# Unit orders as module constants, an optional PSUM-seeded tail, and the start of the first cast-DMA weight tiles in the planned projection/MLP stream

A Trainium2 kernel in Tile, reviewed for correctness before it was run.

## The reference

~~~python
import math
import jax, jax.numpy as jnp
from jax import lax
import numpy as np
D_MODEL = 2048
BATCH = 1
SEQ = 256
DEPTH = 2
MIX_WIDTH = D_MODEL
GLA_HEADS = 8
GLA_DV = (MIX_WIDTH // 2) // GLA_HEADS
GLA_DK = GLA_DV // 2
GLA_GATE_RANK = 16
GLA_GATE_TAU = 16.0
GLA_CHUNK = 64
SB_HEADS = 8
SB_DH = (MIX_WIDTH // 2) // SB_HEADS
SB_BLOCK = 128
D_FF = 4 * D_MODEL
EPS = 1e-6
COL_SIZES = (
    GLA_HEADS * GLA_DK,
    GLA_HEADS * GLA_DK,
    GLA_HEADS * GLA_DV,
    GLA_HEADS * GLA_DV,
    GLA_GATE_RANK,
    SB_HEADS * SB_DH,
    SB_HEADS * SB_DH,
    SB_HEADS * SB_DH,
)
D_IN = sum(COL_SIZES)
COL_SPLITS = tuple(int(v) for v in np.cumsum(COL_SIZES)[:-1])
kernel_name = "hybrid_gla_stickbreaking_parallel_heads"
def rms_norm(x, g):
    xf = x.astype(jnp.float32)
    y = xf * lax.rsqrt(jnp.mean(xf * xf, axis=-1, keepdims=True) + EPS)
    return (y * g.astype(jnp.float32)).astype(x.dtype)
def split_heads(t, n_heads):
    b, s, _ = t.shape
    return t.reshape(b, s, n_heads, -1).transpose(0, 2, 1, 3)
def gla_chunked(q, k, v, log_a):
    b_, h_, t_, dk = q.shape
    dv = v.shape[-1]
    n = t_ // GLA_CHUNK
    f32 = jnp.float32
    q = q.astype(f32).reshape(b_, h_, n, GLA_CHUNK, dk) * (dk ** -0.5)
    k = k.astype(f32).reshape(b_, h_, n, GLA_CHUNK, dk)
    v = v.astype(f32).reshape(b_, h_, n, GLA_CHUNK, dv)
    g = log_a.astype(f32).reshape(b_, h_, n, GLA_CHUNK, dk)
    bcum = jnp.cumsum(g, axis=3)
    b_last = bcum[:, :, :, -1:, :]
    q_e = q * jnp.exp(bcum)
    k_e = k * jnp.exp(-bcum)
    causal = jnp.tril(jnp.ones((GLA_CHUNK, GLA_CHUNK), dtype=bool))
    scores = jnp.einsum('bhncd,bhnsd->bhncs', q_e, k_e)
    scores = jnp.where(causal, scores, 0.0)
    o_intra = jnp.einsum('bhncs,bhnse->bhnce', scores, v)
    k_dec = k * jnp.exp(b_last - bcum)
    u = jnp.einsum('bhncd,bhnce->bhnde', k_dec, v)
    decay = jnp.exp(b_last[:, :, :, 0, :])
    def step(state, inp):
        d, uu = inp
        return d[..., None] * state + uu, state
    s0 = jnp.zeros((b_, h_, dk, dv), f32)
    _, s_prev = lax.scan(step, s0, (jnp.moveaxis(decay, 2, 0), jnp.moveaxis(u, 2, 0)))
    s_prev = jnp.moveaxis(s_prev, 0, 2)
    o_inter = jnp.einsum('bhncd,bhnde->bhnce', q_e, s_prev)
    return (o_intra + o_inter).reshape(b_, h_, t_, dv)
def stick_breaking_attention(q, k, v):
    b_, h_, t_, d = q.shape
    n_blocks = t_ // SB_BLOCK
    qf = q.astype(jnp.float32)
    kf = k.astype(jnp.float32)
    vf = v.astype(jnp.float32)
    scale = 1.0 / math.sqrt(d)
    key_pos = jnp.arange(t_)
    def one_block(i):
        start = i * SB_BLOCK
        qb = lax.dynamic_slice_in_dim(qf, start, SB_BLOCK, axis=2)
        z = jnp.einsum('bhqd,bhkd->bhqk', qb, kf) * scale
        q_pos = start + jnp.arange(SB_BLOCK)
        mask = key_pos[None, :] < q_pos[:, None]
        log_beta = jax.nn.log_sigmoid(z)
        log_1m = jnp.where(mask, jax.nn.log_sigmoid(-z), 0.0)
        suffix = lax.cumsum(log_1m, axis=3, reverse=True) - log_1m
        a = jnp.where(mask, jnp.exp(log_beta + suffix), 0.0)
        return jnp.einsum('bhqk,bhkd->bhqd', a, vf)
    out = lax.map(one_block, jnp.arange(n_blocks))
    return jnp.moveaxis(out, 0, 2).reshape(b_, h_, t_, d)
def hybrid_layer(x, attn_norm, w_in, w_gate_up, b_gate, gla_out_norm,
                 sb_q_norm, sb_k_norm, sb_out_norm, w_o, mlp_norm, w_up, w_down):
    b_, s_, _ = x.shape
    h = rms_norm(x, attn_norm)
    proj = jnp.einsum('bsd,de->bse', h, w_in)
    g_q, g_k, g_v, g_gate, g_lr, s_q, s_k, s_v = jnp.split(proj, COL_SPLITS, axis=-1)
    gate_logits = jnp.einsum('bsr,re->bse', g_lr, w_gate_up) + b_gate
    log_a = jax.nn.log_sigmoid(gate_logits.astype(jnp.float32)) / GLA_GATE_TAU
    o_gla = gla_chunked(split_heads(g_q, GLA_HEADS), split_heads(g_k, GLA_HEADS),
                        split_heads(g_v, GLA_HEADS), split_heads(log_a, GLA_HEADS))
    o_gla = rms_norm(o_gla.transpose(0, 2, 1, 3), gla_out_norm).astype(x.dtype)
    o_gla = o_gla * jax.nn.silu(g_gate.reshape(b_, s_, GLA_HEADS, GLA_DV))
    o_gla = o_gla.reshape(b_, s_, GLA_HEADS * GLA_DV)
    sq = rms_norm(split_heads(s_q, SB_HEADS), sb_q_norm)
    sk = rms_norm(split_heads(s_k, SB_HEADS), sb_k_norm)
    o_sb = stick_breaking_attention(sq, sk, split_heads(s_v, SB_HEADS))
    o_sb = rms_norm(o_sb.transpose(0, 2, 1, 3), sb_out_norm).astype(x.dtype)
    o_sb = o_sb.reshape(b_, s_, SB_HEADS * SB_DH)
    mixed = jnp.concatenate([o_gla, o_sb], axis=-1)
    x = x + jnp.einsum('bse,ed->bsd', mixed, w_o)
    hm = rms_norm(x, mlp_norm)
    up = jnp.square(jax.nn.relu(jnp.einsum('bsd,df->bsf', hm, w_up)))
    return x + jnp.einsum('bsf,fd->bsd', up, w_down)
def setup_inputs(seed: int = 0) -> dict:
    key = jax.random.key(seed)
    ks = jax.random.split(key, 16)
    f32 = jnp.float32
    nrm = lambda k, shape, s: jax.random.normal(k, shape, f32) * s
    gain = lambda k, shape: 1.0 + 0.02 * jax.random.normal(k, shape, f32)
    return {
        "x": jax.random.normal(ks[0], (BATCH, SEQ, D_MODEL), f32),
        "attn_norm": gain(ks[1], (DEPTH, D_MODEL)),
        "w_in": nrm(ks[2], (DEPTH, D_MODEL, D_IN), D_MODEL ** -0.5),
        "w_gate_up": nrm(ks[3], (DEPTH, GLA_GATE_RANK, GLA_HEADS * GLA_DK), GLA_GATE_RANK ** -0.5),
        "b_gate": nrm(ks[4], (DEPTH, GLA_HEADS * GLA_DK), 0.1),
        "gla_out_norm": gain(ks[5], (DEPTH, GLA_DV)),
        "sb_q_norm": gain(ks[6], (DEPTH, SB_DH)),
        "sb_k_norm": gain(ks[7], (DEPTH, SB_DH)),
        "sb_out_norm": gain(ks[8], (DEPTH, SB_DH)),
        "w_o": nrm(ks[9], (DEPTH, MIX_WIDTH, D_MODEL), MIX_WIDTH ** -0.5),
        "mlp_norm": gain(ks[10], (DEPTH, D_MODEL)),
        "w_up": nrm(ks[11], (DEPTH, D_MODEL, D_FF), D_MODEL ** -0.5),
        "w_down": nrm(ks[12], (DEPTH, D_FF, D_MODEL), D_FF ** -0.5),
    }
def reference(x, attn_norm, w_in, w_gate_up, b_gate, gla_out_norm, sb_q_norm,
              sb_k_norm, sb_out_norm, w_o, mlp_norm, w_up, w_down):
    for l in range(DEPTH):
        x = hybrid_layer(x, attn_norm[l], w_in[l], w_gate_up[l], b_gate[l], gla_out_norm[l],
                         sb_q_norm[l], sb_k_norm[l], sb_out_norm[l], w_o[l],
                         mlp_norm[l], w_up[l], w_down[l])
    return x
_drawn_inputs = setup_inputs
def setup_inputs(seed=0):
    import zlib
    import numpy as np
    out = dict(_drawn_inputs(seed))
    spreads = {}
    factors = {'b_gate': 2.973,
     'gla_out_norm': 6.064,
     'sb_q_norm': 7.746,
     'sb_k_norm': 8.0,
     'sb_out_norm': 3.82}
    for name, (base, spread) in spreads.items():
        noise = np.random.default_rng([zlib.crc32(name.encode()), seed]).standard_normal(out[name].shape)
        drawn = base * np.exp(spread * noise) if base else spread * noise
        out[name] = __import__('jax').numpy.asarray(drawn.astype(out[name].dtype))
    for name, factor in factors.items():
        out[name] = (out[name] * factor).astype(out[name].dtype)
    return out
~~~

## The kernel before

This version passed the check below.

Parts that the change does not touch are left out, as marked.

~~~python
import heapq
import math
from contextlib import ExitStack, nullcontext
import concourse.bass as bass
import concourse.tile as tile
from concourse import mybir
from concourse._compat import with_exitstack
from concourse.masks import make_identity
F32 = mybir.dt.float32
F32R = mybir.dt.float32r
BF16 = mybir.dt.bfloat16
AF = mybir.ActivationFunctionType
ALU = mybir.AluOpType
AX = mybir.AxisListType
P = 128
EPS = 1e-6
WARM0, WARM1 = 8, 13
T2 = 5
FAST = (1, 3, 5, 6)
EACH = [0, 0, 1, 1, 1, 1, 2, 3, 3, 3, 3, 2, 5, 5, 5, 5, 4, 6, 6, 6, 6, 4, 7, 7], FAST, (2, 4)
FEWER = [0, 0, 1, 1, 1, 1, 2, 3, 3, 3, 3, 2, 5, 5, 4, 6, 6, 6, 6, 4, 7, 7], (1, 3, 6), (2, 4)
FAST_OF = {"sxh": (0, 1, 3, 5, 6), "sx": FAST}
TWO_WAYS = (("sxh", 0),)
MORE = [0, 0, 0, 0, 2, 1, 1, 1, 1, 2, 3, 3, 3, 3, 4, 5, 5, 5, 5, 4, 6, 6, 6, 6, 7, 7], (0, 1, 3, 5, 6), (2, 4)
OWN = {("up", 0): MORE, ("up", 0, 0): EACH}
CAST, AHEAD_BY = 3, 1
RING, LOWS, ADDS, RAWS = 5, 4, 2, 3
BIG = ("up", "down", "iv", "ik", "iq")
DEPTH = 2
D = 2048
T = 256
NT = T // P
KT = D // P
DFF = 4 * D
H = 8
DK = 64
DV = 128
CHUNK = 64
RANK = 16
GATE_TAU = 16.0
NEG = -1e30
C_GQ, C_GK, C_GV, C_GG = 0, 512, 1024, 2048
C_LR = 3072
C_SQ, C_SK, C_SV = 3088, 4112, 5136
AHEAD = {"iv": C_SV, "ik": C_SK, "iq": C_GQ}
class Plan:
    GAP = 0.06
    class Piece:
        def __init__(self, engine, length, fn, deps, lag, take, sure, give):
            self.engine, self.length, self.fn, self.lag = engine, length, fn, lag
            self.take, self.sure, self.give = take, sure, give
            self.deps = deps
            self.users = []
            self.after = []
    def __init__(self):
        self.pieces = []
    def add(self, engine, length, fn, *deps, lag=0.0, take=0, sure=0, give=0):
        flat = []
        for d in deps:
# ... lines 60 to 62 left out
    def run(self):
# ... lines 64 to 68 left out
        for p in self.pieces:
            if p.engine == "PE":
                p.due = t
                t += p.length
        wait = {p: len(p.deps) for p in self.pieces}
        topo = [p for p in self.pieces if not p.deps]
        for p in topo:
            for u in p.users:
                wait[u] -= 1
                if not wait[u]:
                    topo.append(u)
        assert len(topo) == len(self.pieces)
# ... lines 81 to 159 left out
):
    nc = tc.nc
    PSUM = bass.MemoryType.PSUM
# ... lines 163 to 166 left out
    cpool = ctx.enter_context(tc.tile_pool(name="const", bufs=1, side="right"))
    xpool = ctx.enter_context(tc.tile_pool(name="resid", bufs=1, side="right"))
    apool = ctx.enter_context(tc.tile_pool(name="acts", bufs=17))
    ppool = ctx.enter_context(tc.tile_pool(name="parts", bufs=4))
    wpool = ctx.enter_context(tc.tile_pool(name="weights", bufs=3, side="right"))
    tpool = ctx.enter_context(tc.tile_pool(name="temps", bufs=2, side="right"))
    spool = ctx.enter_context(tc.tile_pool(name="stats", bufs=6, side="right"))
    pools = {}
    scopes = {}
    def open_scope(space, **want):
# ... lines 177 to 179 left out
        for key, bufs in want.items():
            pools[key] = es.enter_context(
                tc.tile_pool(
# ... lines 183 to 187 left out
    def act_tile(dt, shape=(P, 4, T)):
        return apool.tile(list(shape), dt, tag="act", name=nm("act"))
    def ps_tile():
        return pools["ps"].tile([P, 512], F32, tag="ps", name=nm("ps"))
    def acc_tile():
        return pools["acc"].tile([P, 2, 512], F32, tag="acc", name=nm("acc"))
    MLP = ("whi5", "dlo", "sxh", "sx", "ts", "raw2", "chi", "sxk", "sxhk")
    ATT = ("wg", "ident16", "mask16", "tri", "nones", "gmask", "reset", "v4", "lr", "lrT", "ha", "hh", "hl", "hA", "on", "dec", "S", "kdz", "row", "bc", "eg")
    MANUAL = {mybir.EngineType.PE, mybir.EngineType.DVE, mybir.EngineType.Activation}
    def tmp(tag, shape, dt=F32, bufs=2):
        pool = pools["att"] if tag in ATT else pools["mlp"] if tag in MLP else tpool
        return pool.tile(list(shape), dt, tag=tag, name=nm(tag), bufs=bufs)
    def att_psum():
        open_scope("psum", acc=2, ps=4)
    def new_bank(m):
        return pools["m"].tile([P, 512], F32, tag=f"m{m}", name=nm(f"m{m}_"))
    unused = {}
    def mlp_psum(first):
        order = (1, 6, 5, 7) if first else (5, 7, 1, 6)
        open_scope("psum", m=1)
        unused.update((m, new_bank(m)) for m in (*order, 2, 4, 3, 8))
    def bank(m):
        return unused.pop(m, None) or new_bank(m)
    att_psum()
    def stat(n):
        return spool.tile([P, n], F32, tag=f"st{n}", name=nm("st"))
    def f32(ap):
        return ap.bitcast(F32)
    nc.scalar.preload_act_table_set("natural_log_exp_and_others")
    ident = cpool.tile([P, P], F32, name="ident")
# ... lines 218 to 260 left out
    NA = KT * DEPTH
    NB = NA + 4 * DEPTH
    graw = {}
    gcol = [cpool.tile([P, NA], F32, name="gcol_a"), cpool.tile([P, NB], F32, name="gcol_b")]
# ... lines 265 to 287 left out
    gqk = cpool.tile([P, DEPTH], F32, name="gqk")
# ... lines 289 to 300 left out
    xb = [xpool.tile([P, NT, 512], F32, name=f"xb{n}") for n in range(4)]
# ... lines 302 to 310 left out
    newest = {}
    def after(n, fn):
        held.append((clock[0] + n, fn))
    def tick():
# ... lines 315 to 340 left out
    class Operand:
# ... lines 342 to 344 left out
        def pair(self, i):
            self.t[i] = act_tile(F32R, (P, 2, 2, T))
            return self.t[i]
        def parts(self, k):
# ... lines 349 to 354 left out
    def forms(op, i, t, tag):
        both = (tag, i) in TWO_WAYS
        keep = tag is None or both
        e = []
        todo = []
        def sums():
            a11, a21, a12, a22 = (t[:, k, r * P : (r + 1) * P] for k in range(2) for r in range(2))
            n = 4 if keep else 3
            e.append(tmp("t2", [P, 512], bufs=T2)[:, : n * P].rearrange("p (k c) -> p k c", c=P))
            s = e[0][:, 3, :] if keep else a21
            nc.vector.tensor_tensor(e[0][:, 2, :], a21, a11, ALU.subtract)
            nc.vector.tensor_tensor(s, a21, a22, ALU.subtract)
            nc.vector.tensor_tensor(e[0][:, 0, :], a11, s, ALU.subtract)
            nc.vector.tensor_tensor(e[0][:, 1, :], a12, e[0][:, 0, :], ALU.subtract)
        def high():
            if e:
                if both:
                    op.x[i] = tmp(tag + "k", [P, 4, 2, P], F32R, bufs=1)
                elif keep:
                    op.x[i] = act_tile(F32R, (P, 4, 2, P))
                else:
                    op.x[i] = tmp(tag, [P, 3, 2, P], F32R, bufs=len(FAST))
                todo.append((op.x[i], e[0]))
            if i not in op.t:
                todo.append((op.pair(i), t))
            for d, src in todo:
                nc.scalar.activation(d[:, :, 0, :], src, AF.Copy)
        def low():
            for d, src in todo:
                nc.vector.tensor_tensor(d[:, :, 1, :], src, f32(d[:, :, 0, :]), ALU.subtract)
        return sums, high, low
    def operand_parts(op, n, h2, key, l, place):
        i = 2 * n + h2
        got = []
        def turn():
            pt = place()
            for j in range(2):
                for tt in range(NT):
                    c = (2 * h2 + j) * P
                    nc.tensor.transpose(
                        pt[:, j * T + tt * P : j * T + (tt + 1) * P],
                        xb[n][:, tt, c : c + P], ident,
                    )
            got.extend((pt[:, j * T : (j + 1) * T], gain(key, l, 2 * i + j)) for j in range(2))
        def high():
            d = op.pair(i)
            for j, (src, g) in enumerate(got):
                his.append(
                    nc.scalar.activation(d[:, j, 0, :], src, AF.Copy, scale=g).ins
                )
        def low():
            d = op.t[i]
            for j, (src, g) in enumerate(got):
                nc.vector.scalar_tensor_tensor(
                    d[:, j, 1, :], src, g, f32(d[:, j, 0, :]), ALU.mult, ALU.subtract
                )
        def scaled(t=None):
            t = tmp("t2", [P, 2, T], bufs=T2) if t is None else t
            for j, (src, g) in enumerate(got):
# ... lines 414 to 416 left out
    turned0 = {}
    def norm_operand(op, n, key, l, between=None):
        both = [operand_parts(op, n, h2, key, l, ps_tile) for h2 in range(2)]
        got = None
# ... lines 421 to 450 left out
    def new_ssq():
        return spool.tile([P, NT, 4], F32, tag="ssq", name=nm("ssq"), bufs=2)
# ... lines 453 to 465 left out
    def weight_parts(w2d, r0, c0, kt, width, fine=False, halves=1, order=lambda k: None):
        full = 2048 // kt
        raw = wpool.tile([P, kt, full], F32, tag="raw", name=nm("raw"))
# ... lines 469 to 472 left out
        for s in range(2):
            hk = kt // 2
            hi = ppool.tile([P, hk, full], F32R, tag="whi", name=nm("whi"), bufs=4)
            lo = ppool.tile([P, hk, full], F32R, tag="wlo", name=nm("wlo"), bufs=4)
# ... lines 477 to 487 left out
            yield hi, lo
    def unit(op, w2d, row0, c0, width, groups=(0, 1, 2, 3), hooks={}, fine=0, split=False, order=lambda i, k: None):
        acc = acc_tile()
        ng = len(groups)
# ... lines 492 to 553 left out
    def head_sums(ss, src, nh):
# ... lines 555 to 558 left out
        )
    def mul_heads(dst, src, rr, nh):
        nc.vector.tensor_tensor(
            dst.rearrange("p (h d) -> p h d", d=P),
# ... lines 563 to 565 left out
        )
    def sb_qk(acc, c, nh, h0, rst, scale, dst, wait, nat=None):
        w = nh * P
        made = nat is None
# ... lines 570 to 602 left out
    def sb_scores(qT, kT, h):
# ... lines 604 to 619 left out
        W = 3 * T
# ... lines 621 to 632 left out
    def sb_weights(za, zb, sph, spl):
# ... lines 634 to 643 left out
        A = tmp("hA", [P, 3 * T], bufs=1)
# ... lines 645 to 647 left out
    def sb_out(po, j, A, v, h):
# ... lines 649 to 659 left out
        )
    def norm_pair(po, o=None):
        o = tmp("on", [P, 512], bufs=2) if o is None else o
        nc.scalar.activation(o, po, AF.Copy)
# ... lines 664 to 685 left out
    def layer_units(l):
        units = []
        if l >= 0:
            units = [("g", 0, 0), ("o", 0, 0), ("o", 0, 1)]
            units += [(k, q, n2) for q in range(4) for k in ("up", "down") for n2 in range(2)]
        if l + 1 < DEPTH:
            units += [(kind, 0, 0) for kind in AHEAD]
        return units
    natural = {}
    def ordered(l, units, hT, rst, ug, gates_t, mixed=None, ons=None):
        ahead = l + 1 < DEPTH
        wl = w_in[max(l, 0)]
        wn = w_in[l + 1] if ahead else None
        open_scope("sbuf", mlp=1)
        hm = Operand()
        ssq = new_ssq()
        ssq2 = new_ssq()
        plan = Plan()
        add = plan.add
        MM, TR, V2, V1, A2, A1 = 0.227, 0.108, 1.15, 0.61, 1.0, 0.55
        LAND = 7.0
        ADD = 6.0
        def combine(dst, a, b, op=ALU.add):
            nc.vector.tensor_tensor(dst, a, b, op)
        def vector(dst, a, b, *deps, op=ALU.add):
            return add("DVE", V1, lambda: combine(dst(), a(), b(), op), *deps)
        def unit_order(u):
            kind, q, n2 = units[u]
            if kind == "g":
                return [i // 2 for i in range(8)], (), ()
            if kind == "o":
                pairs = ((4, 5, 6, 7, 0, 1, 2, 3), (4, 5, 6, 0, 7, 1, 2, 3))[n2]
                return [j for j in pairs for _ in range(4 if j < 2 else 2)], (0, 1), ()
            if u and units[u - 1][0] == "down" and kind == "iv":
                return FEWER
            return OWN.get((kind, n2, q), OWN.get((kind, n2), EACH))
        def added(u, j):
            return j in unit_order(u)[2]
        def step_banks(u, j, is_fast):
            kind = units[u][0]
            if kind == "g":
                return (1, 6), (1, 6)
            if added(u, j) and not by_columns(u, j):
                return ((2, 4, 3, 8),) * 2
            return ((2, 3), (5, 7), (1, 6), (4,)) if is_fast else ((2, 4), (3, 8))
        banks = {}
        free = {}
        whi, wlo, dlo, raws = [], [], [], []
        up, done = {}, {}
        x_done = {}
        before = [add("PE", 12 * MM, None) for _ in range(RING)]
        for p in before:
            whi.append([p])
        wlo.extend([p] for p in before[-LOWS:])
        gate_done = {}
        def copy_first(tt):
            nc.scalar.activation(
                gates_t[0][:, tt, :], ug[:, tt, :], AF.Copy,
                scale=1.0 if l < 0 else rst[:, tt : tt + 1],
            )
            if tt:
                mlp_psum(l > 0)
        def squares(n, ss):
            return add(
                "ACT", 2 * A1, lambda: norm_squares(n, ss), x_done[n], take=1, sure=1, give=1
            )
        def norm_end(sq, ss):
# ... lines 753 to 764 left out
        for tt in range(NT):
            gate_done[0, tt] = add(
                "ACT", A1, lambda tt=tt: copy_first(tt), before[-2], gate_done.get((0, 0))
            )
        def made(f, got, tag_fast, first):
            box = []
            def part(k):
# ... lines 772 to 781 left out
            )
        def turned(n, h2, m, op, key, ll, sums=False):
            turn, high, low, scaled = operand_parts(op, n, h2, key, ll, lambda: bank(m))
            i = 2 * n + h2
# ... lines 786 to 813 left out
        def load(u, i):
            box = []
            x = len(raws)
            def fn():
                if x % RAWS >= 3:
                    box.append(tmp("raw2", [P, 2, 1024], bufs=RAWS - 3))
                else:
                    box.append(wpool.tile([P, 2, 1024], F32, tag="raw", name=nm("raw")))
                dst, src = box[0], weights(u, i)
                if units[u][0] == "g":
                    dst = dst.rearrange("p k (c n) -> p (k c) n", c=2)
                nc.sync.dma_start(dst, src)
            readers = []
            piece = add("SP", 2.9, fn, lag=LAND)
            if x >= RAWS:
                piece.after = raws[x - RAWS]
            raws.append(readers)
            return (lambda: box[0]), piece, readers
        def by_columns(u, i):
            order = unit_order(u)[0]
            return added(u, i) and i in (order[0], order[-1])
        def high_tile():
            if RING > 4 and len(whi) % RING == 0:
                return lambda: tmp("whi5", [P, 2, 512], F32R, bufs=1)
            return lambda: ppool.tile([P, 2, 512], F32R, tag="whi", name=nm("whi"), bufs=4)
        def rounded(u, j, s):
            box = {}
            sl = slice(s * 512, (s + 1) * 512)
            src = weights(u, j)[:, :, sl] if by_columns(u, j) else weights(u, j)[:, s : s + 1, :]
            def flat(key):
                t = box[key].rearrange("p c n -> p (c n)")
                return t.rearrange("p (k n) -> p k n", k=src.shape[1])
            def high():
                box["h"] = tmp("chi", [P, 2, 512], F32R, bufs=CAST)
                nc.gpsimd.dma_start(flat("h"), src)
            def negated():
                box["l"] = tmp("dlo", [P, 2, 512], F32R, bufs=ADDS)
                nc.scalar.activation(box["l"], f32(box["h"]), AF.Copy, scale=-1.0)
            def add_weights():
                nc.gpsimd.dma_start(flat("l"), src, accum_op=ALU.add)
            users = [[], []]
            h = add("POOL", 1.0, high, chi[-CAST] if len(chi) >= CAST else [], lag=LAND)
            chi.append(users[0])
            if len(late) >= AHEAD_BY:
                late.pop(0)()
            got = [box, h, None, users]
            def rest():
                m = add("ACT", A2, negated, h, dlo[-ADDS] if len(dlo) >= ADDS else [])
                dlo.append(users[1])
                got[2] = add("POOL", 1.0, add_weights, m, lag=ADD)
            late.append(rest)
            return got
        def parts(src, readers, deps, n=2):
            box = {}
            new_high = high_tile()
            def high():
                box["h"] = new_high()
                nc.scalar.activation(box["h"][:, :n], src(), AF.Copy)
            def low():
                box["l"] = ppool.tile([P, 2, 512], F32R, tag="wlo", name=nm("wlo"), bufs=LOWS)
                nc.vector.tensor_tensor(
                    box["l"][:, :n], src(), f32(box["h"][:, :n]), ALU.subtract
                )
            h = add("ACT", A2 if n == 2 else A1, high, deps, whi[-RING], last.get("h"))
            whi.append([])
            lo = add("DVE", V2 if n == 2 else V1, low, h, wlo[-LOWS], last.get("l"))
            last["l"] = lo
            wlo.append([])
            whi[-1].append(lo)
            readers.append(lo)
            last["h"] = h
            readers.append(h)
            return box, h, lo, [whi[-1], wlo[-1]]
        last = {}
        sums13 = []
        chi, late, made_halves = [], [], {}
        every = [
            (u, k, j, order[:k].count(j))
            for u in range(len(units))
            for order, _, by_dma in [unit_order(u)]
            for k, j in enumerate(order) if j in by_dma
        ]
        def halves(u, k):
            at = [e[:2] for e in every].index((u, k))
            for v, i, j, s in every[: at + AHEAD_BY + 1]:
                if (v, i) not in made_halves:
                    made_halves[v, i] = rounded(v, j, s)
            if at + AHEAD_BY >= len(every):
                while late:
                    late.pop(0)()
            return made_halves[u, k]
        def added_steps(u, j):
            kind, q, _ = units[u]
            op = {"up": hm, "down": up.get(q)}.get(kind, hT)
            def blk(k, tt):
                sl = slice(tt * P, (tt + 1) * P)
                return lambda: (op.t[j][:, k, 0, sl], op.t[j][:, k, 1, sl])
            for s in range(2):
                if by_columns(u, j):
                    prods = [
                        (m, [(blk(k, tt), k) for k in range(2)])
                        for tt, m in enumerate(((2, 4), (3, 8))[s])
                    ]
                else:
                    prods = [
                        (m, [(blk(s, tt), c)])
                        for c, ms in enumerate(((2, 4), (3, 8)))
                        for tt, m in enumerate(ms)
                    ]
                yield prods
        def steps(u, j, is_fast, r, ld, readers):
            kind, q, _ = units[u]
            op = {"g": hT_now, "o": mixed, "up": hm, "down": up.get(q)}.get(kind, hT)
            def blk(k, tt, j=j):
                sl = slice(tt * P, (tt + 1) * P)
                return lambda: (op.t[j][:, k, 0, sl], op.t[j][:, k, 1, sl])
            if kind == "g":
                for s in range(2):
                    yield parts(
                        lambda s=s: r()[:, s, :].rearrange("p (c n) -> p c n", c=2),
                        readers, ld,
                    ), [(m, [(blk(k, tt, 2 * j + s), k) for k in range(2)])
                        for tt, m in enumerate((1, 6))]
                return
            kept = kind in AHEAD or ({"up": "sxh", "down": "sx"}.get(kind), j) in TWO_WAYS
            def ext(i):
                return lambda: (op.x[j][:, i, 0, :], op.x[j][:, i, 1, :])
            def row(k):
                return r()[:, k, :].rearrange("p (c n) -> p c n", c=2)
            if not is_fast:
                for c, ms in ((0, (2, 4)), (1, (3, 8))):
                    sl = slice(c * 512, (c + 1) * 512)
                    yield parts(lambda sl=sl: r()[:, :, sl], readers, ld), [
                        (m, [(blk(k, tt), k) for k in range(2)]) for tt, m in enumerate(ms)
                    ]
                return
            def w(k, c):
                return lambda: r()[:, k, c * 512 : (c + 1) * 512]
            def first():
                box["13"] = tmp("ts", [P, 2, 512], bufs=1)
                ends = r().rearrange("p k (c n) -> p (k c) n", c=2)[:, ::3, :]
                combine(box["13"], ends, w(0, 1)().unsqueeze(1).to_broadcast([P, 2, 512]))
            box = {}
            t13 = add("DVE", V2, first, ld, sums13[-1] if sums13 else [])
            t2 = vector(w(0, 1), lambda: box["13"][:, 0, :], w(1, 1), t13)
            sums13.append([])
            low = parts(lambda: row(1), readers, ld)
            yield low, [(2, [(blk(1, 0), 0)]), (3, [(ext(1), 1)])]
            t4 = vector(w(1, 0), w(0, 1), w(1, 0), t2, low[1:3])
            readers.extend((t13, t2, t4))
            yield parts(lambda: box["13"], sums13[-1], t13), [
                (5, [(ext(3) if kept else blk(0, 1), 0)]), (7, [(ext(2), 1)]),
            ]
            yield parts(lambda: row(0), readers, t2), [
                (1, [(blk(0, 0), 0)]), (6, [(ext(0), 1)]),
            ]
            yield parts(lambda: w(1, 0)().unsqueeze(1), readers, t4, 1), [
                (4, [(blk(1, 1), 0)]),
            ]
        def product(m, blocks, box, begin, end):
            if begin:
                banks[m] = bank(m)
            for i, (a, c) in enumerate(blocks):
                ah, al = a()
                h, lo = box["h"][:, c], box["l"][:, c]
                o = banks[m]
                nc.tensor.matmul(o, ah, h, start=begin and i == 0, stop=False)
                nc.tensor.matmul(o, ah, lo, start=False, stop=False)
                nc.tensor.matmul(o, al, h, start=False, stop=end and i + 1 == len(blocks))
        def bk(m):
            return lambda: banks[m]
        def down_tail(u):
            kind, q, n2 = units[u]
            end = kind == "down" and q == 3 and l + 1 == DEPTH
            x11, x21, x12, x22 = (
                (lambda ap=xb[2 * n2 + c][:, tt, :]: ap) for c in range(2) for tt in range(2)
            )
            box = {}
            def dw():
                return box["w"]
            def copy():
                box["w"] = tmp("t2", [P, 512], bufs=T2)
                nc.scalar.activation(box["w"], banks[1], AF.Copy)
            def sums(p):
                c = add("ACT", A1, copy, p[1], take=1, sure=1)
                s = [
                    vector(x12, bk(5), x12, p[5]), vector(x22, bk(5), x22, p[5]),
                    vector(x11, bk(1), x11, p[1]),
                ]
                w = vector(dw, bk(6), dw, c, p[6], op=ALU.subtract)
                a = vector(x12, dw, x12, w, s[0])
                v = vector(dw, bk(7), dw, a, p[7])
                b = vector(x21, x21, dw, v, op=ALU.subtract)
                d = vector(x22, dw, x22, v, b, s[1])
                d.give = 1
                free.update({5: s[:2], 1: [c, s[2]], 6: [w], 7: [v]})
                box["s"] = (s[2], b, a, d)
            def store(c, tt):
                if end:
                    n = 2 * n2 + c
                    nc.sync.dma_start(ov[:, tt, n * 512 : (n + 1) * 512], xb[n][:, tt, :])
            def half(c, p):
                got = []
                for tt, (m, dst) in enumerate((((2, x11), (4, x21)), ((3, x12), (8, x22)))[c]):
                    def fn(m=m, dst=dst, tt=tt):
                        combine(dst(), banks[m], dst())
                        store(c, tt)
                    free[m] = [add("DVE", V1, fn, p[m], box["s"][2 * c + tt] if end else [])]
                    got += [*free[m], box["s"][2 * c + tt]]
                x_done[2 * n2 + c] = got
            return sums, half
        def up_tail(u):
            kind = units[u][0]
            box = {}
            def y(h, tt):
                return lambda: box[h][:, tt, :]
            def copy():
                box[0], box[1] = act_tile(F32, (P, NT, 512)), act_tile(F32, (P, NT, 512))
                nc.scalar.activation(box[0][:, 0, :], banks[1], AF.Copy)
            def new_dw():
                box["w"] = tmp("t2", [P, 512], bufs=T2)
                combine(box["w"], banks[6], box[0][:, 0, :], ALU.subtract)
            def sums(p):
                c = add("ACT", A1, copy, p[1])
                w = add("DVE", V1, new_dw, c, p[6], take=1, sure=1)
                a = vector(y(1, 0), bk(5), lambda: box["w"], w, p[5])
                b = vector(y(0, 1), bk(7), lambda: box["w"], w, a, p[7])
                b.give = 1
                d = vector(y(1, 1), bk(5), y(0, 1), b, p[5])
                free.update({1: [c], 6: [w], 5: [a, d], 7: [b]})
                box["s"] = (c, b, a, d)
            into = kind not in AHEAD
            if not into:
                natural[kind] = box
            def half(h, p):
                box["r", h] = []
                for tt, m in enumerate(((2, 4), (3, 8))[h]):
                    minus = ALU.subtract if (h, tt) == (0, 1) else ALU.add
                    before = [box["s"][2 * h + tt]] + [box["s"][3]] * ((h, tt) == (0, 1))
                    a = vector(y(h, tt), bk(m), y(h, tt), p[m], before, op=minus)
                    free[m] = [a]
                    def relu(tt=tt):
# ... lines 1056 to 1090 left out
        def gate(g):
# ... lines 1092 to 1115 left out
            for hp in range(2):
# ... lines 1117 to 1128 left out
                def turn(e=e, m=m, box=box):
                    pt = bank(m)
                    for b in range(4):
                        nc.tensor.transpose(
                            pt[:, b * P : (b + 1) * P], ons[e][:, b * P : (b + 1) * P], ident
                        )
                    box.append(pt.rearrange("p (h t) -> p h t", t=T))
                gcol = gain("gla", l)
                def high(e=e, box=box):
                    nc.scalar.activation(
                        mixed.pair(e)[:, :, 0, :], box[0], AF.Copy, scale=gcol
                    )
                def low(e=e, box=box):
                    d = mixed.t[e]
                    nc.vector.scalar_tensor_tensor(
                        d[:, :, 1, :], box[0], gcol, f32(d[:, :, 0, :]), ALU.mult, ALU.subtract
                    )
                def scaled(box=box):
                    box.append(tmp("t2", [P, 2, T], bufs=T2))
                    nc.scalar.activation(box[1], box[0], AF.Copy, scale=gcol)
                a = add("DVE", 0.7, gated, ends)
                turns.append((g, 4 * TR, turn, a, m, e, high, low, scaled, box))
        def turn_gated():
            g, cost, turn, a, m, e, high, low, scaled, box = turns.pop(0)
            p = add("PE", cost, turn, a, free[m])
            if e < 2:
                b = add("ACT", A1, scaled, p, take=1)
                free[m] = [b]
                done["o", 0, e] = made(lambda: forms(mixed, e, box[1], "sx"), True, True, b)
            else:
                b = add("ACT", A1, high, p)
                done["o", 0, e] = add("DVE", 0.7, low, b)
                free[m] = [b, done["o", 0, e]]
        def g_tail(p):
            gates_t.append(None)
            def copy(tt, m):
                if tt == 0:
                    gates_t[1] = act_tile(F32, (P, NT, 512))
                nc.scalar.activation(
                    gates_t[1][:, tt, :], banks[m], AF.Copy, scale=rst[:, tt : tt + 1]
                )
            for tt, m in enumerate((1, 6)):
                free[m] = [gate_done.get((1, 0))]
                gate_done[1, tt] = add("ACT", A1, lambda a=(tt, m): copy(*a), p[m], free[m])
                free[m] = [gate_done[1, tt]]
            gate(1)
        for m in (5, 7, 1, 6, 2, 4, 3, 8):
            free[m] = []
        hT_now = hT
        turns, tails = [], {}
        opened = [gate_done[0, 1]] if l < 0 else []
        if l < 0:
            for i in FAST:
                done[units[0][0], 0, i] = made(
                    lambda i=i: forms(hT, i, turned0[i], None), False, True, before[-2]
                )
        else:
            hT = Operand()
            gate(0)
        for u, (kind, q, n2) in enumerate(units):
            order, quick, by_dma = unit_order(u)
            if kind != "g":
                tails[u] = (down_tail if kind in ("o", "down") else up_tail)(u)
            of_pair, uses = {j: 0 for j in order}, []
            for j in order:
                uses.append(step_banks(u, j, j in quick)[of_pair[j]])
                of_pair[j] += 1
            last_use = {m: k for k, ms in enumerate(uses) for m in ms}
            begun, p, running = set(), {}, {}
            was = units[u - 1] if u else None
            raw = {j: load(u, j) for j in dict.fromkeys(order) if j not in by_dma}
            for k, j in enumerate(order):
                if j not in running:
                    running[j] = (
                        added_steps(u, j) if j in by_dma else steps(u, j, j in quick, *raw[j])
                    )
                if j in by_dma:
                    prods = next(running[j])
                    box, h, lo, users = halves(u, k)
                else:
                    (box, h, lo, users), prods = next(running[j])
                ready = done.get((kind, q, j))
                for m, blocks in prods:
                    begin, end = m not in begun, last_use[m] == k
                    begun.add(m)
                    p[m] = add(
                        "PE", 3 * MM * len(blocks),
                        lambda a=(m, blocks, box, begin, end): product(*a),
                        h, lo, ready, free[m] if begin else [], opened if u == 0 else [],
                    )
                    for tile_users in users:
                        tile_users.append(p[m])
                if kind == "g" and k == 4 or kind == "o" and n2 == 0 and k == 5:
                    turn_gated()
                    turn_gated()
                if k < 2 and was and was[0] == "up":
                    tails[u - 1][2](k)
                if k < 2 and was and was[0] == "o":
                    n = 2 * was[2] + k
                    for h2 in range(2):
                        done["up", 0, 2 * n + h2] = turned(
                            n, h2, ((5, 7), (1, 6))[k][h2], hm, "mlp", l, sums=True
                        )
                if 0 <= l < DEPTH - 1 and k < 2 and (units[u] == ("down", 3, 1) or kind == "iv"):
                    n = k + 2 * (kind == "iv")
                    for h2 in range(2):
                        done["iv", 0, 2 * n + h2] = turned(
                            n, h2, ((5, 7), (1, 6))[k][h2], hT, "attn", l + 1, sums=True
                        )
                if kind != "g" and k == max(last_use[m] for m in (5, 7, 1, 6)):
                    tails[u][0](p)
                for c, ms in enumerate(((2, 4), (3, 8))):
                    if kind != "g" and k == max(last_use[m] for m in ms):
                        tails[u][1](c, p)
            if kind == "g":
                g_tail(p)
            if kind == "o" and n2 == 1:
                rr, rr_done = norm_end([squares(n, ssq) for n in range(4)], ssq)
            if units[u] == ("down", 3, 1) and l + 1 < DEPTH:
                st["rst"], rst_done = norm_end([squares(n, ssq2) for n in range(4)], ssq2)
        with tc.manual_schedule(engines=MANUAL):
# ... lines 1250 to 1278 left out
    for l in range(DEPTH):
# ... lines 1280 to 1286 left out
        if l == 0:
            load_small()
            after(5, finish_small)
            after(6, lambda: values(natural["gv"], natural["gv"]))
        def sb_heads(g, v, first):
            state = {}
            def scores(hp):
# ... lines 1294 to 1307 left out
        def keys(g, wait):
            kT[g] = act_tile(F32)
            sb_qk(None, 0, 4, 0, rst, None, kT[g], wait, natural["ik"][g])
        after(2, lambda: keys(0, 5))
        ua = unit(hT, wl, 0, C_LR, RANK + 2 * P)
# ... lines 1313 to 1423 left out
        def gla_pair(e, v, vc):
            pu = ps_tile()
            S = tmp("S", [P, 3, P], bufs=3)
# ... lines 1427 to 1497 left out
_INS = [
# ... lines 1499 to 1501 left out
_OUTS = [((1, 256, 2048), "float32")]
def build(shapes):
# ... lines 1504 to 1508 left out
    for name in _INS:
        shape, dtype = shapes[name]
        args.append(
            nc.dram_tensor(
# ... lines 1513 to 1515 left out
    for i, (shape, dtype) in enumerate(_OUTS):
        dt = _mybir.dt.from_np(_np.dtype(dtype))
        args.append(nc.dram_tensor(f"out_{i}_dram", shape, dt, kind="ExternalOutput").ap())
# ... lines 1519 to 1529 left out
~~~

## The change

The pair orders of the output projection and of the look-ahead units become module constants, with new hooks for spare activation slots and for seeding PSUM banks with the residual so that the PE adds on top. `SEEDED` and `SPARE` are empty, so both hooks stay off. The live part concerns the GpSimd cast DMAs that fill `chi`. In the first pass, ScalarE touches each of the first three tiles so that their DMAs wait for that point, and a later unit's DMA also waits in the plan for the previous unit's first matmul. Early weight traffic should then not compete with more urgent loads.

~~~diff
--- before.py
+++ after.py
@@ -18,11 +18,16 @@
 T2 = 5
 FAST = (1, 3, 5, 6)
 EACH = [0, 0, 1, 1, 1, 1, 2, 3, 3, 3, 3, 2, 5, 5, 5, 5, 4, 6, 6, 6, 6, 4, 7, 7], FAST, (2, 4)
 FEWER = [0, 0, 1, 1, 1, 1, 2, 3, 3, 3, 3, 2, 5, 5, 4, 6, 6, 6, 6, 4, 7, 7], (1, 3, 6), (2, 4)
+LATER = EACH
 FAST_OF = {"sxh": (0, 1, 3, 5, 6), "sx": FAST}
 TWO_WAYS = (("sxh", 0),)
+O0 = [4, 4, 5, 5, 6, 6, 7, 7, 0, 0, 0, 0, 1, 1, 1, 1, 2, 2, 3, 3], (0, 1), ()
+O1 = [4, 4, 5, 5, 6, 6, 0, 0, 0, 0, 7, 7, 1, 1, 1, 1, 2, 2, 3, 3], (0, 1), ()
+SEEDED = ()
 MORE = [0, 0, 0, 0, 2, 1, 1, 1, 1, 2, 3, 3, 3, 3, 4, 5, 5, 5, 5, 4, 6, 6, 6, 6, 7, 7], (0, 1, 3, 5, 6), (2, 4)
+SPARE = ()
 OWN = {("up", 0): MORE, ("up", 0, 0): EACH}
 CAST, AHEAD_BY = 3, 1
 RING, LOWS, ADDS, RAWS = 5, 4, 2, 3
 BIG = ("up", "down", "iv", "ik", "iq")
@@ -368,9 +373,12 @@
             nc.vector.tensor_tensor(e[0][:, 1, :], a12, e[0][:, 0, :], ALU.subtract)
         def high():
             if e:
                 if both:
-                    op.x[i] = tmp(tag + "k", [P, 4, 2, P], F32R, bufs=1)
+                    if tag in SPARE:
+                        op.x[i] = act_tile(F32R, (P, 4, 2, P))
+                    else:
+                        op.x[i] = tmp(tag + "k", [P, 4, 2, P], F32R, bufs=1)
                 elif keep:
                     op.x[i] = act_tile(F32R, (P, 4, 2, P))
                 else:
                     op.x[i] = tmp(tag, [P, 3, 2, P], F32R, bufs=len(FAST))
@@ -713,12 +721,13 @@
             kind, q, n2 = units[u]
             if kind == "g":
                 return [i // 2 for i in range(8)], (), ()
             if kind == "o":
-                pairs = ((4, 5, 6, 7, 0, 1, 2, 3), (4, 5, 6, 0, 7, 1, 2, 3))[n2]
-                return [j for j in pairs for _ in range(4 if j < 2 else 2)], (0, 1), ()
+                return (O0, O1)[n2]
             if u and units[u - 1][0] == "down" and kind == "iv":
                 return FEWER
+            if l >= 0 and kind in AHEAD:
+                return LATER
             return OWN.get((kind, n2, q), OWN.get((kind, n2), EACH))
         def added(u, j):
             return j in unit_order(u)[2]
         def step_banks(u, j, is_fast):
@@ -842,18 +851,28 @@
             src = weights(u, j)[:, :, sl] if by_columns(u, j) else weights(u, j)[:, s : s + 1, :]
             def flat(key):
                 t = box[key].rearrange("p c n -> p (c n)")
                 return t.rearrange("p (k n) -> p k n", k=src.shape[1])
+            def held_tile():
+                box["h"] = tmp("chi", [P, 2, 512], F32R, bufs=CAST)
+                nc.scalar.activation(box["h"][:, 0, :1], ident[:, :1], AF.Copy)
             def high():
-                box["h"] = tmp("chi", [P, 2, 512], F32R, bufs=CAST)
+                if "h" not in box:
+                    box["h"] = tmp("chi", [P, 2, 512], F32R, bufs=CAST)
                 nc.gpsimd.dma_start(flat("h"), src)
             def negated():
                 box["l"] = tmp("dlo", [P, 2, 512], F32R, bufs=ADDS)
                 nc.scalar.activation(box["l"], f32(box["h"]), AF.Copy, scale=-1.0)
             def add_weights():
                 nc.gpsimd.dma_start(flat("l"), src, accum_op=ALU.add)
             users = [[], []]
-            h = add("POOL", 1.0, high, chi[-CAST] if len(chi) >= CAST else [], lag=LAND)
+            first = None
+            if l < 0 and len(chi) < CAST:
+                first = add("ACT", 0.2, held_tile, before[0])
+            h = add(
+                "POOL", 1.0, high, first, chi[-CAST] if len(chi) >= CAST else [],
+                started[u - 1] if u else [], lag=LAND,
+            )
             chi.append(users[0])
             if len(late) >= AHEAD_BY:
                 late.pop(0)()
             got = [box, h, None, users]
@@ -885,9 +904,9 @@
             readers.append(h)
             return box, h, lo, [whi[-1], wlo[-1]]
         last = {}
         sums13 = []
-        chi, late, made_halves = [], [], {}
+        chi, late, made_halves, started = [], [], {}, {}
         every = [
             (u, k, j, order[:k].count(j))
             for u in range(len(units))
             for order, _, by_dma in [unit_order(u)]
@@ -903,9 +922,9 @@
                     late.pop(0)()
             return made_halves[u, k]
         def added_steps(u, j):
             kind, q, _ = units[u]
-            op = {"up": hm, "down": up.get(q)}.get(kind, hT)
+            op = {"o": mixed, "up": hm, "down": up.get(q)}.get(kind, hT)
             def blk(k, tt):
                 sl = slice(tt * P, (tt + 1) * P)
                 return lambda: (op.t[j][:, k, 0, sl], op.t[j][:, k, 1, sl])
             for s in range(2):
@@ -934,9 +953,9 @@
                         readers, ld,
                     ), [(m, [(blk(k, tt, 2 * j + s), k) for k in range(2)])
                         for tt, m in enumerate((1, 6))]
                 return
-            kept = kind in AHEAD or ({"up": "sxh", "down": "sx"}.get(kind), j) in TWO_WAYS
+            kept = kind in AHEAD or ({"up": "sxh", "down": "sx", "o": "sx"}.get(kind), j) in TWO_WAYS
             def ext(i):
                 return lambda: (op.x[j][:, i, 0, :], op.x[j][:, i, 1, :])
             def row(k):
                 return r()[:, k, :].rearrange("p (c n) -> p c n", c=2)
@@ -969,18 +988,23 @@
             ]
             yield parts(lambda: w(1, 0)().unsqueeze(1), readers, t4, 1), [
                 (4, [(blk(1, 1), 0)]),
             ]
-        def product(m, blocks, box, begin, end):
-            if begin:
+        def product(m, blocks, box, begin, end, seeded):
+            if begin and m not in seeded:
                 banks[m] = bank(m)
             for i, (a, c) in enumerate(blocks):
                 ah, al = a()
                 h, lo = box["h"][:, c], box["l"][:, c]
                 o = banks[m]
-                nc.tensor.matmul(o, ah, h, start=begin and i == 0, stop=False)
-                nc.tensor.matmul(o, ah, lo, start=False, stop=False)
-                nc.tensor.matmul(o, al, h, start=False, stop=end and i + 1 == len(blocks))
+                check = dict(skip_group_check=True) if m in seeded else {}
+                nc.tensor.matmul(
+                    o, ah, h, start=begin and i == 0 and m not in seeded, stop=False, **check
+                )
+                nc.tensor.matmul(o, ah, lo, start=False, stop=False, **check)
+                nc.tensor.matmul(
+                    o, al, h, start=False, stop=end and i + 1 == len(blocks), **check
+                )
         def bk(m):
             return lambda: banks[m]
         def down_tail(u):
             kind, q, n2 = units[u]
@@ -1021,8 +1045,54 @@
                     free[m] = [add("DVE", V1, fn, p[m], box["s"][2 * c + tt] if end else [])]
                     got += [*free[m], box["s"][2 * c + tt]]
                 x_done[2 * n2 + c] = got
             return sums, half
+        def seed(m, x):
+            banks[m] = bank(m)
+            nc.scalar.activation(banks[m], x(), AF.Copy)
+        def seeded_tail(u):
+            kind, q, n2 = units[u]
+            end = kind == "down" and q == 3 and l + 1 == DEPTH
+            x11, x21, x12, x22 = (
+                (lambda ap=xb[2 * n2 + c][:, tt, :]: ap) for c in range(2) for tt in range(2)
+            )
+            seeds = {
+                m: add("ACT", A1, lambda m=m, x=x: seed(m, x), free[m], gate_done[0, 1], x_done.get(2 * n2 + c))
+                for m, x, c in ((2, x11, 0), (4, x21, 0), (3, x12, 1), (8, x22, 1))
+            }
+            box = {}
+            def dw():
+                return box["w"]
+            def new_dw():
+                box["w"] = tmp("t2", [P, 512], bufs=T2)
+                combine(box["w"], banks[6], x11(), ALU.subtract)
+            def sums(p):
+                c = add(
+                    "ACT", A1, lambda: nc.scalar.activation(x11(), banks[1], AF.Copy),
+                    p[1], seeds[2],
+                )
+                w = add("DVE", V1, new_dw, c, p[6], take=1, sure=1)
+                a = vector(x12, bk(5), dw, w, p[5], seeds[3])
+                b = vector(dw, bk(7), dw, a, p[7])
+                d = vector(x22, bk(5), dw, b, p[5], seeds[8])
+                free.update({1: [c], 6: [w], 5: [a, d], 7: [b]})
+                box["s"] = (c, b, a, d)
+            def half(c, p):
+                got = []
+                for tt, (m, dst) in enumerate((((2, x11), (4, x21)), ((3, x12), (8, x22)))[c]):
+                    def fn(m=m, dst=dst, tt=tt):
+                        if m == 4:
+                            combine(dst(), banks[m], dw(), ALU.subtract)
+                        else:
+                            combine(dst(), banks[m], dst())
+                        if end:
+                            n = 2 * n2 + c
+                            nc.sync.dma_start(ov[:, tt, n * 512 : (n + 1) * 512], xb[n][:, tt, :])
+                    before = [box["s"][2 * c + tt], seeds[m]] + [box["s"][3]] * (m == 4)
+                    free[m] = [add("DVE", V1, fn, p[m], before, give=m == 4)]
+                    got += free[m]
+                x_done[2 * n2 + c] = got
+            return seeds, sums, half
         def up_tail(u):
             kind = units[u][0]
             box = {}
             def y(h, tt):
@@ -1150,9 +1220,9 @@
                 turns.append((g, 4 * TR, turn, a, m, e, high, low, scaled, box))
         def turn_gated():
             g, cost, turn, a, m, e, high, low, scaled, box = turns.pop(0)
             p = add("PE", cost, turn, a, free[m])
-            if e < 2:
+            if e in O0[1] + O1[1]:
                 b = add("ACT", A1, scaled, p, take=1)
                 free[m] = [b]
                 done["o", 0, e] = made(lambda: forms(mixed, e, box[1], "sx"), True, True, b)
             else:
@@ -1186,9 +1256,12 @@
             hT = Operand()
             gate(0)
         for u, (kind, q, n2) in enumerate(units):
             order, quick, by_dma = unit_order(u)
-            if kind != "g":
+            seeds = {}
+            if (kind, n2) in SEEDED:
+                seeds, *tails[u] = seeded_tail(u)
+            elif kind != "g":
                 tails[u] = (down_tail if kind in ("o", "down") else up_tail)(u)
             of_pair, uses = {j: 0 for j in order}, []
             for j in order:
                 uses.append(step_banks(u, j, j in quick)[of_pair[j]])
@@ -1212,11 +1285,13 @@
                     begin, end = m not in begun, last_use[m] == k
                     begun.add(m)
                     p[m] = add(
                         "PE", 3 * MM * len(blocks),
-                        lambda a=(m, blocks, box, begin, end): product(*a),
+                        lambda a=(m, blocks, box, begin, end, seeds): product(*a),
                         h, lo, ready, free[m] if begin else [], opened if u == 0 else [],
+                        seeds.get(m) if begin else [],
                     )
+                    started.setdefault(u, p[m])
                     for tile_users in users:
                         tile_users.append(p[m])
                 if kind == "g" and k == 4 or kind == "o" and n2 == 0 and k == 5:
                     turn_gated()
~~~

## The check

The check is the build for the chip, then a run in the instruction-level simulator with its race detector on. The run must end, and the outputs must be finite and agree with the reference within bounds. The ways it can end:

A. it passes
B. a data race: two accesses to the same memory (SBUF, PSUM or DRAM) that nothing orders, a PSUM bank conflict among them
C. a semaphore race: a wait that different increments can meet, or an increment or clear that is not ordered with a wait and can change what the wait sees
D. deadlock or hang: instructions wait on each other for ever, whether the build finds the cycle, the simulator stops, or the run times out
E. NaN or inf turns up in an output or on the way
F. wrong values: finite, but they differ from the reference by more than the check allows
G. a read of memory that was never written or still holds another tile's data, or an access out of bounds
H. the build refuses the kernel: no space, an operand or instruction that the hardware rules do not allow, or a check of the builder such as low-precision accumulation
I. the chip stops the program with an error

## The review, before the run

**What is live.** `SEEDED = ()` keeps `seeds = {}`, so `seeded_tail` never runs. In `product`, `m not in seeded` is always true and `check` is `{}`. The start and stop flags therefore equal the old ones. The hazard of a ScalarE seed followed by matmuls without a start flag is dead code here. `SPARE = ()` keeps the old `tag + "k"` tile.

**Orders.** `O0` expands to 4,4,5,5,6,6,7,7, four 0s, four 1s, 2,2,3,3, which is what the old comprehension gave. `O1` puts the four 0s between 6,6 and 7,7, also as before.
- `LATER = EACH` matches the old lookup, because `OWN` has only `up` keys. The `FEWER` test still comes first.
- `e in O0[1] + O1[1]` is `e in (0, 1, 0, 1)`, the same set as `e < 2`.
- The new `"o": "sx"` entry asks for `("sx", j)` in `TWO_WAYS`, which holds only `("sxh", 0)`, so `kept` is unchanged.
- `added_steps` for `"o"` is never reached, because the third field of both orders is empty.

**`started[u - 1]`.** A missing key would stop the build.
- `rounded(v, …)` runs from `halves(u, k)` with a look-ahead of one entry, so v is u or u+1.
- The first DMA step of a unit is k=6 in `EACH` and `FEWER` and k=4 in `MORE`. `started.setdefault(u, p[m])` has already run at k=0.
- With l=0 the first such unit is index 3, and units 0 to 2 are already recorded.
- With l=-1, unit 0 takes the `[]` branch.

**Plan cycles.** The new edge goes from an early PE piece of unit u-1 to a later POOL piece of unit u. No PE piece before unit u needs that DMA. `EACH` has four DMA steps per unit, so `chi[-CAST]` usually already forces something later than the new edge. The edge matters mainly for the first three tiles of a pass. `first` may be `None`, which `add` already accepts, as in `last.get("h")`.

**`chi` tiles.** There are `CAST = 3` slots, and held tiles are made only while `len(chi) < CAST`, so exactly three.
- Each `high` depends on its `held_tile` and reuses `box["h"]`, so there is no second allocation.
- The fourth tile is created in `high`, after the users of tile 0. All three held writes are its ancestors or have long been ready.
- The ScalarE write of one column comes before the DMA over the whole tile. Tile tracks this write-after-write, so GpSimd waits for ScalarE.
- The DMA overwrites the touched column, so `ident` values cannot reach a matmul. `negated` and the matmuls read after the DMA.

**Legality of the touch.** `box["h"][:, 0, :1]` and `ident[:, :1]` are both [128, 1]. The conversion is F32 to F32R with Copy, as in many other ScalarE writes here. `ident` is a long-lived constant. No SBUF space is added.

**ScalarE order.** ScalarE is under `manual_schedule`, so a held write that waits for pool space would block the queue. The first `parts` call already writes `whi5` from the same `mlp` pool on ScalarE, so this kind of wait was there before. The held write depends only on `before[0]`, and nothing later on ScalarE has to release its slot.

**PSUM.** Bank allocation, `free[m]` and the start/stop flags are unchanged on the live path.

**Numerics.** The products, sums and accumulating DMA are the same. Only timing moves.

**Least trust.** The three 0.2-long ScalarE pieces and the later POOL pieces shift the greedy plan. That can change the order in which the 17 `act` slots and the `t2` slots are first written. `take`, `sure` and `give` guard the tagged `t2` uses. The `act` slots have no such guard in the shown code, and `Plan.run` is partly omitted. A slot deadlock at build is the most plausible failure, but the shift is small.

Chances: A 0.89, B 0.01, C 0.01, D 0.04, E 0.005, F 0.015, G 0.01, H 0.015, I 0.005.

Forecast: A.

## The result

The version passed the check. It also gave the right result on a Trainium2 chip.

## Why

**The seeding path is off.** `SEEDED = ()` means `(kind, n2) in SEEDED` is never true. `seeds` stays `{}`, `m not in seeded` is always true, and `start=begin and i == 0 and m not in seeded` reduces to the old flag. `check` is `{}`, so no group check is skipped. `SPARE = ()` keeps the old allocation in the same way.

**The orders are the same lists.** `O0` and `O1` spell out what the removed comprehension produced. `LATER = EACH` equals the old lookup, because `OWN` holds only `up` keys, and the test that returns `FEWER` still comes first. `e in O0[1] + O1[1]` selects pairs 0 and 1, as `e < 2` did. A different place for a pair could have moved `last_use`, and with it the step where a tail is planned.

**`started[u - 1]` always has its key.** `halves` builds `every[: at + AHEAD_BY + 1]`. With `AHEAD_BY` at 1, the tile built belongs to unit u or u+1. At u+1 the lookup is `started[u]`, which is set at k=0, while the first DMA step comes at k=6 (`EACH`, `FEWER`) or k=4 (`MORE`). In the pass with l=0, unit 3 is the first with DMA steps, and units 0 to 2 have already recorded a piece. Each of these orders has four DMA steps, so a look-ahead of five from the last step of u would reach u+2 and read `started[u + 1]` before it exists. The build would then stop (not run).

**The plan gains no cycle.** The new edge runs from the first PE piece of one unit to a weight load of the next. From the fourth tile of a pass on, `chi[-CAST]` already demands products that come later, so the edge can add something only for the first three tiles of a pass. In the pass with l=-1 those belong to unit 0, which has no such edge. The edge orders pieces in the plan. It is not itself a data dependency between instructions.

**The held tiles keep the numbers.** In the first pass `len(chi) < CAST` gives three held tiles for three slots. `held_tile` stores the tile in `box["h"]`, and `if "h" not in box` makes `high` fill that same tile. The plan edge `first` puts the ScalarE touch before the DMA in code order. The two writes overlap, so Tile makes the DMA wait.

The DMA then covers the whole tile, including the touched column. `negated` and the products depend on `h` and read afterwards. Two slips were close:
- Touching after the DMA would leave `ident` values in one column of `box["h"]`. After `negated` as well, `box["l"]` would no longer make up the difference and the products would be wrong. Before `negated`, the low part would absorb most of the error (not run).
- Allocating again in `high` would put the touch and the DMA in different tiles, so no overlapping write would tie the DMA to its touch, and six tiles instead of three would pass through the three slots (not run).

**What is not settled.** Most of `Plan.run` and part of `open_scope` are left out above. That no slot wait closes a cycle on ScalarE is therefore known from the passing run, not from a line. No timing is shown, so whether holding the loads helps is open. Nothing here tests the seeded path. The Trainium skill's page "PSUM — Partial Sum Buffer" says ScalarE writes do not set the written bits, so that path would rest on bits left by earlier matmuls.

## On a chip

The simulator fixes one timing of ScalarE, GpSimd and the DMA engines, and a chip may show others; the Trainium skill's page "DMA: Bandwidth & Descriptors" says an accumulating DMA reads its destination and writes it later with nothing holding the bytes in between, so `add_weights` relies on its wait for `negated`. The reported chip result was right, which supports that ordering without covering every timing.

## The review in hindsight

The forecast was right. The deciding steps were three: the empty `SEEDED` makes `seeded_tail` and the changed start flags inert; `started[u - 1]` was checked against the look-ahead of one; and "The DMA overwrites the touched column" closed the one new data hazard.

Two supporting sentences claim more than they show. "All three held writes are its ancestors or have long been ready" is only half an argument. The fourth tile depends on the products of tile 0, and no edge leads to it from the held writes of tiles 1 and 2; their order rests on the plan taking the POOL pieces in the order they were added, since each `high` depends on its own `held_tile`.

"nothing later on ScalarE has to release its slot" follows within the `chi` tag from its three slots, but for the space of the pool it is stated without a line. The existing first write of `whi5` in the same pool makes it plausible but does not prove it. The review did name slot order as the least certain place, which is consistent with both gaps.

## What to carry to other kernels

When a change adds large inactive hooks, find the constants that switch them and reduce each changed expression to its value, then spend the effort on what still runs. When a dummy write is used to delay a DMA, check that both address the same tile, that the dummy write comes first in code order, and that the DMA covers every touched byte before any reader. When a dictionary filled during construction is read by look-ahead code, count how far ahead the read can reach.
